# A change to a kernel

A Trainium2 kernel in raw Bass. Each change is traced through the code before it is run; then its result is given, and at the end why.

## The inputs

From the reference program:

~~~python
D_MODEL = 1024
BATCH = 1
SEQ = 256
DEPTH = 1
HEAD_DIM = 64
DIL_GROUPS = ((128, 1), (512, 4), (2048, 16))
DIL_HEADS_PER_GROUP = 4
DIL_HEADS = DIL_HEADS_PER_GROUP * len(DIL_GROUPS)
DIL_OUT = DIL_HEADS_PER_GROUP * HEAD_DIM
SB_HEADS = 8
SB_OUT = SB_HEADS * HEAD_DIM
ROPE_THETA = 500000.0
ROPE_DIMS = HEAD_DIM // 4
Q_BLOCK = 128
N_EXPERTS = 32
TOP_K = 4
D_EXPERT = D_MODEL
SWIGLU_ALPHA = 1.702
SWIGLU_LIMIT = 7.0
MOE_BLOCK = 256
NORM_EPS = 1e-6
NEG_INF = -1e30
IN_COLS = 3 * DIL_HEADS * HEAD_DIM + 3 * SB_HEADS * HEAD_DIM + 2 * D_MODEL
kernel_name = "hybrid_dilated_stickbreaking_moe_layer"
_drawn_inputs = setup_inputs
def setup_inputs(seed: int = 0) -> dict:
    key = jax.random.key(seed)
    ks = jax.random.split(key, 24)
    def normal(k, shape, scale):
        return jax.random.normal(k, shape, jnp.float32) * scale
    L, D, E, F = DEPTH, D_MODEL, N_EXPERTS, D_EXPERT
    positions = (jnp.arange(SEQ, dtype=jnp.int32)[None, :]
                 + jax.random.randint(ks[2], (BATCH, 1), 0, 4096, dtype=jnp.int32))
    return {
        "x": normal(ks[0], (BATCH, SEQ, D), 1.0),
        "c": normal(ks[1], (BATCH, D), 1.0),
        "positions": positions,
        "ada_w": normal(ks[3], (L, D, 6 * D), D ** -0.5),
        "ada_b": normal(ks[4], (L, 6 * D), 0.01),
        "norm_mix_pre": 1.0 + normal(ks[5], (L, D), 0.05),
        "norm_mix_post": 1.0 + normal(ks[6], (L, D), 0.05),
        "norm_ffn_pre": 1.0 + normal(ks[7], (L, D), 0.05),
        "norm_ffn_post": 1.0 + normal(ks[8], (L, D), 0.05),
        "w_in": normal(ks[9], (L, D, IN_COLS), D ** -0.5),
        "w_branch_a": normal(ks[10], (L, DIL_OUT, D), DIL_OUT ** -0.5),
        "w_branch_b": normal(ks[11], (L, SB_OUT, D), SB_OUT ** -0.5),
        "w_out": normal(ks[12], (L, D, D), D ** -0.5),
        "w_router": normal(ks[13], (L, D, E), D ** -0.5),
        "b_router": normal(ks[14], (L, E), 0.01),
        "w_up": normal(ks[15], (L, E, D, 2 * F), D ** -0.5),
        "b_up": normal(ks[16], (L, E, 2 * F), 0.01),
        "w_down": normal(ks[17], (L, E, F, D), F ** -0.5),
        "b_down": normal(ks[18], (L, E, D), 0.01),
    }
def setup_inputs(seed=0):
    import zlib
    import numpy as np
    out = dict(_drawn_inputs(seed))
    spreads = {}
    factors = {'b_up': 8.0, 'b_down': 8.0}
    for name, (base, spread) in spreads.items():
        noise = np.random.default_rng([zlib.crc32(name.encode()), seed]).standard_normal(out[name].shape)
        drawn = base * np.exp(spread * noise) if base else spread * noise
        out[name] = __import__('jax').numpy.asarray(drawn.astype(out[name].dtype))
    for name, factor in factors.items():
        out[name] = (out[name] * factor).astype(out[name].dtype)
    return out
~~~

## The kernel

This version passes the check below. Parts that the changes do not touch are left out, as marked.

~~~python
from contextlib import ExitStack
import numpy as np
import concourse.bass as bass
from concourse import mybir
ALU = mybir.AluOpType
ACT = mybir.ActivationFunctionType
F32 = mybir.dt.float32
I32 = mybir.dt.int32
AX_X = mybir.AxisListType.X
ds = bass.ds
P = 128
D = 1024
KT = D // P
T = 256
TT = T // P
HD = 64
NG, SLOTS = 3, 4
DIL_W = NG * SLOTS * HD
# ... lines 19 to 24 left out
GB = GA + D
HALF = 8
E = 32
# ... lines 28 to 32 left out
SCALE = HD ** -0.5
NEG = -1e30
CW = 512
RING = 6
PASSES = [[(4, 0)], [(2, 0)], [(1, 0)], [(1, 0), (4, 128)], [(1, 0), (2, 128)], [(1, 0), (1, 128)]]
# ... lines 38 to 51 stand in the diff
def constants():
    i = np.arange(P)
    c = np.zeros((P, C_W), np.float32)
    c[:, C_ID:C_ID + P] = np.eye(P)
    c[:, C_ONE:C_ONE + P] = 1.0
    c[:, C_LE:C_LE + P] = i[:, None] <= i[None, :]
    c[:, C_GE:C_GE + P] = i[:, None] >= i[None, :]
    c[:, C_ST:C_ST + P] = i[:, None] < i[None, :]
    c[:, C_NG:C_NG + P] = np.where(i[:, None] < i[None, :], 0.0, NEG)
    c[:, C_IOTA:C_IOTA + T] = np.arange(T)[None, :]
    at = C_MASK
    for tt in range(TT):
        for window, dil in ((128, 1), (512, 4), (2048, 16)):
            dist = (tt * P + i)[:, None] - np.arange((tt + 1) * P)[None, :]
            ok = (dist >= 0) & (dist <= window) & (dist % dil == 0)
            c[:, at:at + dist.shape[1]] = np.where(ok, 0.0, NEG)
            at += dist.shape[1]
    freq = (500000.0 ** (-(np.arange(HALF, dtype=np.float32) * 2.0 / (2 * HALF)))).astype(np.float32)
    c[:, C_FREQ:C_FREQ + HALF] = freq[None, :]
    c[:, C_EPS] = EPS
# ... lines 72 to 77 stand in the diff
    b = np.float32(np.round((2 * np.pi - float(a)) * 2.0 ** 20) / 2.0 ** 20)
    return float(a), float(b), float(np.float32(2 * np.pi - float(a) - float(b)))
class Units:
    def __init__(self, full, free):
        self.full, self.free, self.count, self.place = full, free, [0] * 8, {}
    def add(self, name, bank):
        self.place[name] = (bank, self.count[bank])
        self.count[bank] += 1
    def bank(self, name):
        return self.place[name][0]
    def wait_free(self, eng, name):
        b, n = self.place[name]
        if not isinstance(n, int) or n > 0:
            eng.wait_ge(self.free[b], n)
    def wait_full(self, eng, name):
        b, n = self.place[name]
        eng.wait_ge(self.full[b], n + 1)
    def wait_read(self, eng, name):
        b, n = self.place[name]
        eng.wait_ge(self.free[b], n + 1)
def layer_kernel(nc, a, out):
    ctx = ExitStack()
    with ctx:
# ... lines 101 to 105 left out
        cst = sb("cst", C_W)
        x_res = sb("x_res", TT * D)
        xn = sb("xn", TT * D)
        hT = sb("hT", KT * T)
# ... lines 110 to 112 left out
        grow = sb("grow", D)
        b_down_sb = sb("b_down_sb", D, rows=E)
        bup = sb("bup", CW)
        silu_rep = sb("silu_rep", KT * 32)
        w_router_sb = sb("w_router_sb", KT * E)
        cols = sb("cols", R_N)
        mod = sb("mod", 48)
        small = sb("small", 96)
# ... lines 121 to 123 left out
        b_router_sb = sb("b_router_sb", E, rows=1)
        cls_i = sb("cls_i", E + 1, I32)
        ident = cst[:, C_ID:C_ID + P]
        ones = cst[:, C_ONE:C_ONE + P]
        tri_le = cst[:, C_LE:C_LE + P]
# ... lines 129 to 133 left out
        def chunk(g, width=CW, kt=KT):
            return slot(g)[:, 0:kt * width].rearrange("p (k n) -> p k n", k=kt)
        x3 = x_res[:, :].rearrange("p (t d) -> p t d", t=TT)
        xn3 = xn[:, :].rearrange("p (t d) -> p t d", t=TT)
        hT3 = hT[:, :].rearrange("p (k t) -> p k t", k=KT)
        def region(at, shape):
            n = int(np.prod(shape))
            v = arena[:, at:at + n]
            if len(shape) == 2:
                v = v.rearrange("p (x y) -> p x y", x=shape[0])
            elif len(shape) == 3:
                v = v.rearrange("p (x y z) -> p x y z", x=shape[0], y=shape[1])
            return v
# ... lines 147 to 150 left out
        gates = region(10752, (16, T))
        sbw = region(10752, (10, TRI))
        prob = xn[:, 0:NG * P + NG * T]
        probT = region(8704, (NG, TRI))
        merged = region(0, (KT, T))
        brw = region(2048, (4, T))
        h2 = region(0, (TT, D))
        XT = region(2048, (KT, T))
        hid = region(4096, (2, 4 * CW // 2))
        hidT = region(6144, (2, D))
        Y = region(8192, (2, D))
        S = region(10240, (TT, T))
        Sg = region(10752, (2, TT * P))
        GT = region(11264, (2, T))
        GTg = {4: hT[:, 0:4 * T].rearrange("p (g t) -> p g t", g=4),
               2: hT[:, 4 * T:6 * T].rearrange("p (g t) -> p g t", g=2)}
        xw = region(11776, (8, T))
        pick = yaT[:, :].rearrange("p (c m) -> p c m", c=4)
        lg = region(13824, (8, TT * E))
        posm = region(14336, (TT, E + 1))
        gate = region(14336 + 2 * (E + 1), (TT, E + 1))
# ... lines 172 to 177 stand in the diff
        diag2 = region(2048, (D,))
        psum = ctx.enter_context(nc.psum_tensor("psum", [P, 8 * 512], F32))
        ps = [psum[:, b * 512:(b + 1) * 512] for b in range(8)]
        bank_full = [sem(f"bank_full{b}") for b in range(8)]
        bank_free = [sem(f"bank_free{b}") for b in range(8)]
        slot_full = [sem(f"slot_full{s}") for s in range(RING)]
        ld_cst, ld_rows, ld_x, ld_pos, ld_small = map(sem, (
            "ld_cst", "ld_rows", "ld_x", "ld_pos", "ld_small"))
# ... lines 186 to 191 left out
        dl_p, sig_ready, merged_ready, diag_ready, x1_ready = map(sem, (
            "dl_p", "sig_ready", "merged_ready", "diag_ready", "x1_ready"))
        x1n_ready, sel_ready, lexp_ready, lmax_ready, gate_ready = map(sem, (
            "x1n_ready", "sel_ready", "lexp_ready", "lmax_ready", "gate_ready"))
# ... lines 196 to 199 left out
        rms_ready, sq_ready = map(sem, (
            "rms_ready", "sq_ready"))
# ... lines 202 to 204 left out
        part_full, part_read, gt_zero = sem("part_full"), sem("part_read"), sem("gt_zero")
# ... lines 206 to 209 left out
        def add_chunk(name, src, kt=KT, width=CW):
            where[name] = len(front)
            front.append((src.rearrange("(k p) n -> p k n", p=P), kt, width))
        ada = a["ada_w"][0]
        w_in = a["w_in"][0]
        for m in range(4):
            add_chunk(f"ada{m}", ada[:, m * CW:(m + 1) * CW])
        for name, c0 in (("sbq", QB), ("sbk", KB), ("sbv", VB), ("qk0", 0), ("qk1", CW), ("qk2", 2 * CW), ("va0", VA)):
            add_chunk(name, w_in[:, c0:c0 + CW])
        add_chunk("va1", w_in[:, VA + CW:VA + DIL_W], KT, DIL_W - CW)
        for m in range(4):
# ... lines 221 to 230 stand in the diff
        un = Units(bank_full, bank_free)
        un.add("rows", 7)
        for q in range(4):
            un.add(f"hT{q}", q)
        for m in range(4):
            un.add(f"ar{m}", 4 + m % 2)
        un.add("ada_a", 7)
        rot = []
        for n in ("sbq0", "sbq1", "sbk0", "sbk1", "sbv0", "sbv1", "qk00", "qk01", "qk10", "qk11", "qk20", "qk21",
# ... lines 240 to 247 left out
        for i in range(SLOTS):
# ... lines 249 to 251 left out
            for g in range(NG):
# ... lines 253 to 258 left out
        for m in range(4, 10):
            un.add(f"ar{m}", 4 + m % 2)
        un.add("ada_b", 6)
        un.add("grow1a", 6)
        un.add("grow1b", 7)
        for dh in range(2):
            for tt in range(TT):
# ... lines 266 to 279 stand in the diff
            un.add(f"acc{b}", b)
        released = {}
        for name, unit in [(f"ada{m}", f"ar{m}") for m in range(12)] + [("sbq", "sbq1"), ("sbk", "sbk1"),
                           ("sbv", "sbv1"), ("qk0", "qk01"), ("qk1", "qk11"), ("qk2", "qk21"), ("va0", "va01"),
                           ("va1", "va1"), ("gate0", "g1"), ("gate1", "g3"), ("gate2", "g5"), ("gate3", "g7"),
                           ("wa", "br7"), ("wb", "br7"), ("wo0", "y10"), ("wo1", "y11")]:
            b, n = un.place[unit]
            released[name] = (bank_full[b], n + 1)
# ... lines 288 to 309 left out
        @block.sync
        def _(sp):
            rows = small_rows
            for r, name, count in ((R_C, "c", KT), (R_ADAB, "ada_b", 48), (R_G, "norm_mix_pre", KT),
# ... lines 314 to 320 stand in the diff
                    sp.wait_ge(*released[names[g - RING]])
                sp.dma_start(chunk(g, width, kt), src).then_inc(slot_full[g % RING], 16)
            def expert_chunks(e, first):
                for c in range(6):
                    if first:
                        sp.wait_ge(*released[names[NF + c - RING]])
                    elif c < 4:
                        sp.wait_ge(up_full, e * 4 - 3 + c)
                    else:
                        sp.wait_ge(dn_full, e * 2 - 1 + c - 4)
                    to, full, _ = expert_slot(e, c)
                    to = to.rearrange("p (k n) -> p k n", k=KT)
                    if c < 4:
                        src = a["w_up"][0][ds(e, 1), :, c * CW:(c + 1) * CW]
                        sp.dma_start(to, src.rearrange("e (k p) n -> p (e k) n", p=P)).then_inc(full, 16)
                        continue
                    src = a["w_down"][0][ds(e, 1), :, (c - 4) * CW:(c - 3) * CW]
                    src = src.rearrange("e (u h s f) n -> u h f (e s) n", u=2, h=2, s=SUB)
                    for u in range(2):
                        for h in range(2):
                            sp.dma_start(to[h * 64:(h + 1) * 64, u * SUB:(u + 1) * SUB, :],
# ... lines 342 to 345 left out
            for tt in range(TT):
                sp.wait_ge(out_ready, 2 * (tt + 1))
                sp.dma_start(out[0, tt * P:(tt + 1) * P, :], xn3[:, tt, :]).then_inc(stored, 16)
            sp.wait_ge(stored, 16 * TT)
        @block.tensor
        def _(pe):
            def arrived(name):
                g = where[name]
                pe.wait_ge(slot_full[g % RING], 16 * (g // RING + 1))
                return g
            def fill(name, steps):
                un.wait_free(pe, name)
                for s in steps:
                    ins = pe.matmul(s[0], s[1], s[2], start=s[3], stop=s[4], skip_group_check=True)
                ins.then_inc(bank_full[un.bank(name)], 1)
            def turn(name, pairs):
# ... lines 362 to 364 left out
                ins.then_inc(bank_full[un.bank(name)], 1)
            def bank(name):
                return ps[un.bank(name)]
            def tok_unit(name, w, tt, width=CW, col=0, last=True, first=True):
                o = bank(name)[:, col:col + width]
                return [(o, hT3[:, k, tt * P:(tt + 1) * P], w[:, k, 0:width], k == 0, k == KT - 1) for k in range(KT)]
            def chan_unit(name, w, m0):
                r = []
                for m in range(2):
                    c0 = (m0 + m) * P
# ... lines 375 to 381 stand in the diff
                    fill(name, [(bank(name)[32 * (k % 4):32 * (k % 4) + 32, :], silu_rep[:, k * 32:(k + 1) * 32],
# ... lines 383 to 394 stand in the diff
                    if n:
                        columns(n - 1, ms[n - 1])
                columns(len(ms) - 1, ms[-1]).then_inc(bank_full[un.bank(unit)], 1)
            pe.wait_ge(ld_cst, 16)
            pe.wait_ge(ld_rows, 96)
            turn("rows", [(bank("rows")[:, 0:R_N], small_rows[:, :], cst[0:R_N, C_ID:C_ID + R_N])])
            for q in range(4):
                if q == 0:
                    pe.wait_ge(xn_ready, 1)
# ... lines 404 to 416 stand in the diff
            def sb_head(h):
                r = slice(h % 2 * HD, h % 2 * HD + HD)
                return sbT[r, h // 2, :], sbT[r, 4 + h // 2, :]
            def sb_scores(h):
# ... lines 421 to 425 left out
                fill(f"z{h}", [(z[:, 0:T], k[:, 0:P], q, True, True),
                               (z[:, T:TRI], k[:, P:T], q[:, P:T], True, True)])
            def sb_sums(h):
# ... lines 429 to 431 left out
                fill(f"c{h}", [(c[:, 0:T], tri_ge, sp_[:, 0:T], True, False),
                               (c[:, P:T], ones, sp_[:, T:TRI], False, True),
                               (c[:, T:TRI], tri_ge, sp_[:, T:TRI], True, True)])
            def sb_out(h):
# ... lines 436 to 444 left out
                if h % 2:
                    ins.then_inc(bank_full[un.bank(name)], 1)
            dil = [("qk00", "qk0", 0), ("qk01", "qk0", 1), ("qk10", "qk1", 0), ("qk11", "qk1", 1),
                   ("qk20", "qk2", 0), ("qk21", "qk2", 1), ("va00", "va0", 0), ("va01", "va0", 1)]
            for h in range(SB_H + 2):
                if h < len(dil):
                    unit, cname, tt = dil[h]
# ... lines 452 to 476 left out
            for i in range(SLOTS):
# ... lines 478 to 501 left out
                for g in range(NG):
                    h = g * SLOTS + i
                    pe.matmul(o[:, 0:T], vtok[:, 0, h * HD:(h + 1) * HD], probT[:, g, 0:T],
                              start=(g == 0), stop=False, skip_group_check=True)
                    ins = pe.matmul(o[:, P:T], vtok[:, 1, h * HD:(h + 1) * HD], probT[:, g, T:TRI],
                                    start=False, stop=(g == NG - 1), skip_group_check=True)
                if i % 2:
                    ins.then_inc(bank_full[un.bank(name)], 1)
            ga_, gb_ = arrived("wa"), arrived("wb")
            wa, wb = chunk(ga_, D, 2), chunk(gb_, D, 4)
            for n in ("sbo0", "sbo1", "sbo2", "sbo3", "dlo0", "dlo1"):
                un.wait_read(pe, n)
            for m in range(KT):
                b = bank(f"br{m}")
                fill(f"br{m}", [(b[:, 0:T], wa[:, k, m * P:(m + 1) * P],
# ... lines 517 to 565 stand in the diff
                un.wait_free(pe, f"acc{b}")
                pe.matmul(ps[b][:, :], gT[0:E, tt * P:(tt + 1) * P], b_down_sb[:, dh * 512:(dh + 1) * 512],
                          start=True, stop=True, skip_group_check=True)
            for n in ("hb00", "hb01", "hb10", "hb11"):
                un.wait_read(pe, n)
            un.wait_read(pe, "grow2a")
            un.wait_read(pe, "grow2b")
            pe.wait_ge(cls_ready, 1)
            def gather(b, q, first, end):
                for i in range(2):
                    for tt in range(TT):
                        ins = pe.matmul(ps[b][:, i * T:i * T + end - first], h2[:, tt, (2 * q + i) * P:(2 * q + i + 1) * P],
                                        S[:, tt, first:end], start=(tt == 0), stop=(tt == 1), skip_group_check=True)
# ... lines 579 to 582 left out
            with pe.Fori(0, E) as e:
                cls = pe.value_load(cls_i[0:1, ds(e, 1)])
                def body(k):
# ... lines 586 to 607 left out
                    else:
                        pe.sem_inc(xe_full, 4)
# ... lines 610 to 660 left out
                    for p, (G, _) in enumerate(passes):
                        W = CW // G
                        for g in range(G):
                            for tt in range(TT):
                                gates_ = (GT[:, p, :] if G == 1 else GTg[G][:, g, :])[:, tt * P:(tt + 1) * P]
                                for d in range(2):
                                    ins = pe.matmul(ps[2 * tt + d][:, g * W:(g + 1) * W], gates_,
                                                    Y[:, p, d * W:(d + 1) * W],
                                                    start=False, stop=True, skip_group_check=True)
# ... lines 670 to 673 left out
                    if n_p == 1:
                        pe.sem_inc(part_full, 8)
                by_class(pe, cls, body)
        @block.scalar
        def _(act):
# ... lines 679 to 689 stand in the diff
                n_sq[0] += 1
                act.activation(junk, src, ACT.Square, accum_out=small[:, dst + tt:dst + tt + 1]).then_inc(sq_ready, 1)
                act.wait_ge(sq_ready, n_sq[0])
                act.activation(small[:, dst + tt:dst + tt + 1], small[:, dst + tt:dst + tt + 1], ACT.Sqrt,
                               scale=1.0 / D, bias=cst[:, C_EPS:C_EPS + 1]).then_inc(rms_ready, 1)
            act.wait_ge(ld_cst, 16)
            for tt in range(TT):
                root_mean_square(x3[:, tt, :], tt, 18, qk[:, tt, 0:D])
            un.wait_read(act, "rows")
            act.activation(small[:, 8:16], cols[:, R_C:R_C + KT], ACT.Exp, scale=-1.0).then_inc(ec_ready, 1)
            act.wait_ge(ang_ready, 1)
            act.activation(rope[:, 4 * 16:6 * 16], rope[:, 2 * 16:4 * 16], ACT.Sin).then_inc(rope_ready, 1)
            def copy_out(name, dst, src=None):
                un.wait_full(act, name)
                b = ps[un.bank(name)]
                ins = act.activation(dst, b[:, :] if src is None else src, ACT.Copy)
# ... lines 706 to 715 stand in the diff
                copy_out(f"sbk{m}", two(sbT[:, 4 + 2 * m:6 + 2 * m, :]))
            for tt in range(TT):
                copy_out(f"sbv{tt}", vtok[:, tt, DIL_W:DIL_W + SB_W])
            def sb_exp(h):
                act.wait_ge(sb_na, h + 1)
                act.activation(sbw[:, 2 + h % 2, :], sbw[:, h % 2, :], ACT.Exp).then_inc(sb_e, 1)
                act.wait_ge(sb_e, h + 1)
                act.activation(sbw[:, h % 2, :], sbw[:, 2 + h % 2, :], ACT.Ln, bias=1.0).then_inc(sb_ln, 1)
            def sb_weights(h):
                act.wait_ge(sb_l, h + 1)
                act.activation(sbw[:, 4 + h % 2, :], sbw[:, 8 + h % 2, :], ACT.Exp).then_inc(sb_w, 1)
            def sb_copy(p):
                copy_out(f"sbo{p}", ybT[:, p * T:(p + 1) * T], ps[un.bank(f"sbo{p}")][:, 0:T])
            dil = [("qk00", 0, 0), ("qk01", 1, 0), ("qk10", 0, 1), ("qk11", 1, 1), ("qk20", 0, 2), ("qk21", 1, 2),
                   ("va00", 0, 3), ("va01", 1, 3)]
            for h in range(SB_H + 2):
                if h < len(dil):
                    n, tt, c = dil[h]
                    dst = qk[:, tt, c * CW:(c + 1) * CW] if c < 3 else vtok[:, tt, 0:CW]
                    copy_out(n, dst)
# ... lines 736 to 743 left out
            for u in range(6):
                copy_out(f"qkT{u}", two(qkT[:, 2 * u:2 * u + 2, :]))
            def gate_copy(n):
                copy_out(f"g{n}", two(gates[:, 2 * n:2 * n + 2, :]))
            for i in range(SLOTS):
                act.wait_ge(dl_max, i + 1)
                act.activation(prob[:, 0:NG * P], prob[:, 0:NG * P], ACT.Exp, bias=small[:, 26:27], scale=SCALE,
                               accum_out=small[:, 28:29]).then_inc(dl_exp, 1)
                act.activation(prob[:, NG * P:], prob[:, NG * P:], ACT.Exp, bias=small[:, 27:28], scale=SCALE,
                               accum_out=small[:, 29:30]).then_inc(dl_exp, 1)
                gate_copy(2 * i)
                for g in range(NG):
                    copy_out(f"pT{i}{g}", probT[:, g, :], ps[un.bank(f"pT{i}{g}")][:, 0:TRI])
                gate_copy(2 * i + 1)
                if i % 2:
                    p = i // 2
                    copy_out(f"dlo{p}", yaT[:, p * T:(p + 1) * T], ps[un.bank(f"dlo{p}")][:, 0:T])
            un.wait_read(act, "g7")
# ... lines 762 to 789 stand in the diff
            act.wait_ge(cls_ready, 1)
            for q in range(4):
                act.wait_ge(xg_full, q + 1)
                rows_out(4 + q, q, 0, P).then_inc(xg_read, 1)
            act.wait_ge(gt_zero, 1)
            with act.Fori(0, E) as e:
                cls = act.value_load(cls_i[0:1, ds(e, 1)])
                def body(k):
# ... lines 798 to 811 left out
                    else:
                        act.wait_ge(xe_full, 4 * e + 4)
                        act.sem_inc(xe_read, 4)
# ... lines 815 to 822 left out
                    if n_p == 1:
                        act.wait_ge(sg_ready, 8 * e + 4)
                        act.sem_inc(sg_ready, 4)
# ... lines 826 to 830 left out
        def _(v):
            n_chain = [0]
            def link(ins):
                n_chain[0] += 1
                ins.then_inc(chain, 1)
                v.wait_ge(chain, n_chain[0])
            def rstd(dst, n):
                v.wait_ge(rms_ready, 2 * n)
                link(v.reciprocal(dst, dst))
            un.wait_full(v, "rows")
            ins = v.tensor_copy(cols[:, :], ps[7][:, 0:R_N])
            ins.then_inc(bank_free[7], 1)
# ... lines 843 to 847 left out
            v.sem_inc(xn_ready, 1)
# ... lines 849 to 856 left out
            v.wait_ge(ld_cst, 16)
# ... lines 858 to 866 left out
            for q, (quarter, add) in enumerate(((0.0, 0.0), (0.25, float(np.pi / 2)))):
                to = arg[:, q * n:(q + 1) * n]
# ... lines 869 to 876 left out
            v.sem_inc(ang_ready, 1)
            def mod_part(unit, m0, m1):
                un.wait_full(v, unit)
                ins = v.tensor_tensor(mod[:, m0:m1], ps[un.bank(unit)][:, 0:m1 - m0], cols[:, m0:m1], ALU.add)
                ins.then_inc(bank_free[un.bank(unit)], 1)
                un.wait_read(v, unit)
# ... lines 883 to 888 left out
            for q in range(4):
                un.wait_full(v, f"hT{q}")
# ... lines 891 to 894 left out
                ins.then_inc(bank_free[q], 1)
            def blocks(ap):
                return ap[:, 0:P], ap[:, T:TRI]
            def sb_first(h):
# ... lines 899 to 903 left out
                v.tensor_scalar(zs, z, SCALE, None, ALU.mult).then_inc(bank_free[un.bank(f"z{h}")], 1)
# ... lines 905 to 908 left out
            def sb_second(h):
# ... lines 910 to 915 left out
                v.sem_inc(sb_sp, 1)
            def sb_third(h):
# ... lines 918 to 920 left out
                ins.then_inc(bank_free[un.bank(f"c{h}")], 1)
# ... lines 922 to 925 left out
                v.sem_inc(sb_l, 1)
# ... lines 927 to 951 left out
            v.sem_inc(rot_done, 1)
            for i in range(SLOTS):
# ... lines 954 to 961 left out
                ins.then_inc(bank_free[2], 1)
# ... lines 963 to 966 left out
                ins.then_inc(bank_free[3], 1)
# ... lines 968 to 973 left out
                ins.then_inc(bank_free[4], 1)
# ... lines 975 to 977 left out
                v.sem_inc(dl_max, 1)
# ... lines 979 to 982 left out
                v.sem_inc(dl_p, 1)
            v.wait_ge(sig_ready, 4)
            for m in range(KT):
                un.wait_full(v, f"br{m}")
                b = ps[un.bank(f"br{m}")]
                v.tensor_tensor(brw[:, 2 * (m % 2), :], b[:, 0:T], gates[:, m, :], ALU.mult)
                ins = v.tensor_tensor(brw[:, 2 * (m % 2) + 1, :], b[:, T:2 * T], gates[:, KT + m, :], ALU.mult)
                ins.then_inc(bank_free[un.bank(f"br{m}")], 1)
                un.wait_read(v, f"br{m}")
                ins = v.tensor_tensor(merged[:, m, :], brw[:, 2 * (m % 2), :], brw[:, 2 * (m % 2) + 1, :], ALU.add)
            link(ins)
            v.sem_inc(merged_ready, 1)
            def diagonals(dst, m0, gain, wait=None):
                link(v.tensor_tensor(small[:, 80:88], mod[:, m0:m0 + KT],
                                     cols[:, R_G + gain * KT:R_G + (gain + 1) * KT], ALU.mult))
                for k in range(KT):
                    ins = v.tensor_scalar(dst[:, k * P:(k + 1) * P], ident, small[:, 80 + k:81 + k], None, ALU.mult)
                link(ins)
                v.sem_inc(diag_ready, 1)
            mod_part("ada_b", 16, 40)
# ... lines 1003 to 1012 stand in the diff
                    ins = v.scalar_tensor_tensor(out=w, in0=ps[un.bank(n_)][:, :], scalar=small[:, 38 + tt:39 + tt],
                                                 in1=grow[:, dh * 512:(dh + 1) * 512], op0=ALU.mult, op1=ALU.mult)
                    ins.then_inc(bank_free[un.bank(n_)], 1)
                    un.wait_read(v, n_)
# ... lines 1017 to 1027 stand in the diff
                    k = 2 * q + i
# ... lines 1029 to 1038 stand in the diff
            link(ins)
            link(v.tensor_scalar(small[:, 50:52], top[:, :, 0:1].rearrange("p a b -> p (a b)"), -1.0, None, ALU.mult))
            v.sem_inc(lmax_ready, 1)
            link(v.memset(top[:, :, TOPK:8], 3e38))
            for tt in range(TT):
                ins = v.match_replace(out=rest[:, tt * E:(tt + 1) * E], in_to_replace=top[:, tt, :],
                                      in_values=logit[:, tt * E:(tt + 1) * E], imm_value=-3e38)
            link(ins)
            link(v.tensor_tensor(sel, rest, logit, ALU.not_equal))
            v.sem_inc(sel_ready, 1)
            v.wait_ge(lexp_ready, 2)
            link(v.tensor_tensor(expl, expl, sel, ALU.mult))
            link(v.tensor_reduce(small[:, 52:54], expl.rearrange("p (t e) -> p t e", t=TT), AX_X, ALU.add))
            link(v.reciprocal(small[:, 54:56], small[:, 52:54]))
            link(v.memset(arena[:, 14336:14336 + 4 * (E + 1)], 0.0))
            link(v.memset(posm2, 0.0))
            for tt in range(TT):
                ins = v.tensor_scalar(gate[:, tt, 0:E], expl[:, tt * E:(tt + 1) * E], small[:, 54 + tt:55 + tt], None,
                                      ALU.mult)
            link(ins)
# ... lines 1059 to 1068 stand in the diff
                v.tensor_scalar(posm2[:, tt, 0:E], lg[:, 4, tt * E:(tt + 1) * E], -1.0 - P, None, ALU.add)
            link(v.memset(lg[:, 6, 0:E + 1], 0.0))
            for least in CLASS_FROM:
# ... lines 1072 to 1081 stand in the diff
                def gated(k):
                    for p, (G, t0) in enumerate(PASSES[k]):
                        slots = cst[:, {1: C_IOTA, 2: C_I64, 4: C_I32}[G]:][:, 0:P]
                        for tt in range(TT):
                            ins = v.tensor_scalar(Sg[:, p, tt * P:(tt + 1) * P], slots,
                                                  (posm2 if t0 else posm)[:, tt, ds(e, 1)],
                                                  gate[:, tt, ds(e, 1)], ALU.is_equal, ALU.mult)
                    ins.then_inc(s_ready, 1)
# ... lines 1090 to 1095 stand in the diff
                v.wait_ge(xg_full, 4 * e + 4)
                v.wait_ge(gt_full, e + 1)
                v.wait_ge(xe_full, 4 * e + 4)
                v.tensor_copy(pick, ident[:, ds(e * 4, 4)].rearrange("p (c m) -> p c m", m=1).broadcast_to(
                    [P, 4, P])).then_inc(pick_ready, 1)
                one_hot(e + 1, v.value_load(cls_i[0:1, ds(e + 1, 1)]))
                def body(k):
                    passes = PASSES[k]
                    n_p = len(passes)
                    def clamped(j):
                        c, p = j // n_p, j % n_p
                        last = p == n_p - 1
                        W = CW // passes[p][0]
# ... lines 1109 to 1115 left out
                    def finish(j):
# ... lines 1117 to 1119 left out
                        v.tensor_tensor(xw[:, 6 + j % 2, 0:h], xw[:, j % 2, 0:h], xw[:, 4 + j % 2, 0:h],
                                        ALU.mult).then_inc(m_ready, 1)
                        v.wait_ge(m_ready, 8 * e + j + 1)
                        to = hid[:, p, c // 2 * 2 * h:(c // 2 + 1) * 2 * h].rearrange("p (q c f) -> p q c f", c=2, f=64)
                        v.scalar_tensor_tensor(out=to[:, :, c % 2, :],
                                               in0=xw[:, 2 + j % 2, 0:h].rearrange("p (q f) -> p q f", f=64), scalar=1.0,
                                               in1=xw[:, 6 + j % 2, 0:h].rearrange("p (q f) -> p q f", f=64),
                                               op0=ALU.add, op1=ALU.mult).then_inc(act_ready, 1)
# ... lines 1128 to 1132 left out
                    if n_p == 1:
                        v.wait_ge(act_ready, 8 * e + 4)
                        for s_ in (g_ready, m_ready, act_ready):
                            v.sem_inc(s_, 4)
# ... lines 1137 to 1152 left out
                    if n_p == 1:
                        v.sem_inc(part_read, 8)
                by_class(v, cls, body)
            rstd(small[:, 46:48], 4)
            un.wait_read(v, "grow2a")
            un.wait_read(v, "grow2b")
            for tt in range(TT):
                for dh in range(2):
# ... lines 1161 to 1163 left out
                    v.tensor_tensor(w, w, x3[:, tt, dh * 512:(dh + 1) * 512], ALU.add).then_inc(out_ready, 1)
# ... lines 1165 to 1178 left out
~~~

## The check

Each version is built for the chip and then run in the instruction-level simulator with its race detector on. The run must end, and the outputs must be finite and agree with the reference within bounds. A version can fail by a data race, a semaphore race, a deadlock, NaN or inf, wrong values, a read of memory that it has not written, or a refusal by the build. The simulator fills memory that was never written with NaN and refuses most reads of bytes that still belong to an earlier tile.

## Change 1, to the kernel above

~~~diff
--- before.py
+++ after.py
@@ -38,14 +38,17 @@
 CLASS_FROM = [33, 65, 129, 161, 193]
 SUB = 4
 TRI = 384
-C_ID, C_ONE, C_LE, C_GE, C_ST, C_NG, C_IOTA = 0, 128, 256, 384, 512, 640, 768
+C_ID = 0
+C_EPS = C_ID + P
+C_SEL = C_EPS + 1
+C_FREQ = C_SEL + 1
+C_FIRST = C_FREQ + HALF
+C_ONE, C_LE, C_GE, C_ST, C_NG, C_IOTA = (C_FIRST + i * P for i in range(6))
 C_MASK = C_IOTA + T
-C_FREQ = C_MASK + NG * P + NG * T
-C_EPS = C_FREQ + HALF
-C_SEL = C_EPS + 1
-C_I32 = C_SEL + 1
+C_I32 = C_MASK + NG * P + NG * T
 C_I64 = C_I32 + P
-C_W = C_I64 + P
+C_STACK = C_I64 + P
+C_W = C_STACK + E
 R_ADAB, R_G = 0, 48
 R_C = R_G + 4 * KT
 R_N = R_C + KT
@@ -72,6 +75,7 @@
     c[:, C_SEL] = i % 32 == 0
     c[:, C_I32:C_I32 + P] = (i % 32)[None, :]
     c[:, C_I64:C_I64 + P] = (i % 64)[None, :]
+    c[:, C_STACK:C_STACK + E] = i[:, None] % E == np.arange(E)[None, :]
     return c
 def two_pi_parts():
     a = np.float32(6.28125)
@@ -172,6 +176,8 @@
         top = region(14336 + 4 * (E + 1), (TT, 8))
         posm2 = region(14336 + 4 * (E + 1) + 16, (TT, E + 1))
         gT = region(14592, (T,))
+        lpT = region(10240, (T,))
+        row2 = region(4096, (D,))
         def junk(tt):
             return arena[:, 8192 + tt * D:8192 + (tt + 1) * D]
         diag1 = hT[:, 0:D]
@@ -221,10 +227,10 @@
             add_chunk(f"gate{m}", w_in[:, GA + m * CW:GA + (m + 1) * CW])
         add_chunk("wa", a["w_branch_a"][0], 2, D)
         add_chunk("wb", a["w_branch_b"][0], 4, D)
+        add_chunk("wo0", a["w_out"][0][:, 0:CW])
         for m in range(4, 10):
             add_chunk(f"ada{m}", ada[:, m * CW:(m + 1) * CW])
-        for m in range(2):
-            add_chunk(f"wo{m}", a["w_out"][0][:, m * CW:(m + 1) * CW])
+        add_chunk("wo1", a["w_out"][0][:, CW:D])
         for m in range(10, 12):
             add_chunk(f"ada{m}", ada[:, m * CW:(m + 1) * CW])
         NF = len(front)
@@ -266,14 +272,15 @@
                 un.add(f"y{tt}{dh}", 2 * tt + dh)
         for q in range(4):
             un.add(f"h2T{q}", 4 + q)
-        un.add("logit", 0)
+        un.add("ar10", 0)
+        un.add("ar11", 1)
+        un.add("ada_c", 0)
+        un.add("lpart", 2)
+        un.add("logit", 3)
         for n, b in (("hb00", 4), ("hb01", 5), ("hb10", 6), ("hb11", 7)):
             un.add(n, b)
-        un.add("ar10", 2)
-        un.add("ar11", 3)
-        un.add("ada_c", 1)
         un.add("gateT", 2)
-        un.add("rank", 3)
+        un.add("rank", 1)
         un.add("grow2a", 4)
         un.add("grow2b", 5)
         for b in range(4):
@@ -314,7 +321,7 @@
                                    (R_G + KT, "norm_mix_post", KT), (R_G + 2 * KT, "norm_ffn_pre", KT),
                                    (R_G + 3 * KT, "norm_ffn_post", KT)):
                 sp.dma_start(rows[r:r + count, :], a[name][0].rearrange("(k p) -> k p", p=P)).then_inc(ld_rows, 16)
-            sp.dma_start(cst[:, :], a["cst"]).then_inc(ld_cst, 16)
+            sp.dma_start(cst[:, 0:C_FIRST], a["cst"][:, 0:C_FIRST]).then_inc(ld_cst, 16)
             sp.dma_start(x3, a["x"][0].rearrange("(t p) d -> p t d", p=P)).then_inc(ld_x, 16)
             for g, (src, kt, width) in enumerate(front):
                 if g >= RING:
@@ -375,7 +382,7 @@
                     r += [(bank(name)[:, m * T:(m + 1) * T], w[:, k, c0:c0 + P], hT3[:, k, :], k == 0, k == KT - 1)
                           for k in range(KT)]
                 return r
-            def ada_part(unit, ms):
+            def ada_part(unit, ms, rows_sb):
                 def rows(m):
                     name = f"ar{m}"
                     w = chunk(arrived(f"ada{m}"))
@@ -383,12 +390,13 @@
                                  w[:, k, :], k < 4, k >= 4) for k in range(KT)])
                 def columns(n, m):
                     un.wait_read(pe, f"ar{m}")
+                    if n == 0:
+                        un.wait_free(pe, unit)
                     for q in range(4):
                         ins = pe.matmul(bank(unit)[:, 4 * n + q:4 * n + q + 1],
-                                        grow[:, m % 2 * CW + q * P:m % 2 * CW + (q + 1) * P],
+                                        rows_sb[:, m % 2 * CW + q * P:m % 2 * CW + (q + 1) * P],
                                         cst[:, C_SEL:C_SEL + 1], start=True, stop=True, skip_group_check=True)
                     return ins
-                un.wait_free(pe, unit)
                 pe.wait_ge(silu_ready, 1)
                 for n, m in enumerate(ms):
                     rows(m)
@@ -404,13 +412,21 @@
                 turn(f"hT{q}", [(ps[q][:, i * T + tt * P:i * T + (tt + 1) * P],
                                  xn3[:, tt, (2 * q + i) * P:(2 * q + i + 1) * P], ident)
                                 for i in range(2) for tt in range(TT)])
-            ada_part("ada_a", range(4))
-            for q in range(4):
-                un.wait_read(pe, f"hT{q}")
+            ada_part("ada_a", range(4), grow)
             for n in ("sbq", "sbk"):
                 g = arrived(n)
                 for m in range(2):
-                    fill(f"{n}{m}", chan_unit(f"{n}{m}", chunk(g), 2 * m))
+                    steps = chan_unit(f"{n}{m}", chunk(g), 2 * m)
+                    if n == "sbq" and m == 0:
+                        un.wait_free(pe, "sbq0")
+                        for k in range(KT - 1):
+                            if k % 2 == 0:
+                                un.wait_read(pe, f"hT{k // 2}")
+                            pe.matmul(steps[k][0], steps[k][1], steps[k][2], start=k == 0, stop=False,
+                                      skip_group_check=True)
+                        steps = steps[KT - 1:]
+                    fill(f"{n}{m}", steps)
+            pe.wait_ge(ld_cst, 32)
             g = arrived("sbv")
             for tt in range(TT):
                 fill(f"sbv{tt}", tok_unit(f"sbv{tt}", chunk(g), tt))
@@ -517,49 +533,60 @@
                                         yaT[:, k * T:(k + 1) * T], k == 0, k == 1) for k in range(2)] +
                             [(b[:, T:2 * T], wb[:, k, m * P:(m + 1) * P],
                               ybT[:, k * T:(k + 1) * T], k == 0, k == 3) for k in range(4)])
-            ada_part("ada_b", range(4, 10))
+            def y_unit(tt, dh):
+                w = chunk(arrived(f"wo{dh}"))
+                n = f"y{tt}{dh}"
+                fill(n, [(bank(n)[:, :], merged[:, k, tt * P:(tt + 1) * P], w[:, k, :], k == 0, k == KT - 1)
+                         for k in range(KT)])
+            pe.wait_ge(merged_ready, 1)
+            y_unit(0, 0)
+            y_unit(1, 0)
+            ada_part("ada_b", range(4, 10), grow)
             def spread(unit, n, dg, half):
                 pe.wait_ge(diag_ready, n)
                 fill(unit, [(bank(unit)[:, :], ones, dg[:, half * 512:(half + 1) * 512], True, True)])
+            y_unit(0, 1)
             spread("grow1a", 1, diag1, 0)
             spread("grow1b", 1, diag1, 1)
-            pe.wait_ge(merged_ready, 1)
-            for dh in range(2):
-                g = arrived(f"wo{dh}")
-                for tt in range(TT):
-                    n = f"y{tt}{dh}"
-                    fill(n, [(bank(n)[:, :], merged[:, k, tt * P:(tt + 1) * P], chunk(g)[:, k, :],
-                                    k == 0, k == KT - 1) for k in range(KT)])
-            pe.wait_ge(x1n_ready, 1)
+            y_unit(1, 1)
+            ada_part("ada_c", range(10, 12), row2)
+            pe.wait_ge(x1n_ready, 2)
             for q in range(4):
                 turn(f"h2T{q}", [(ps[4 + q][:, i * T + tt * P:i * T + (tt + 1) * P],
                                   xn3[:, tt, (2 * q + i) * P:(2 * q + i + 1) * P], ident)
                                  for i in range(2) for tt in range(TT)])
-            for q in range(4):
-                un.wait_read(pe, f"h2T{q}")
             pe.wait_ge(ld_small, 64)
-            fill("logit", [s for tt in range(TT) for s in
-                           [(ps[0][:, tt * E:(tt + 1) * E], hT3[:, k, tt * P:(tt + 1) * P],
-                             w_router_sb[:, k * E:(k + 1) * E], k == 0, False) for k in range(KT)] +
-                           [(ps[0][:, tt * E:(tt + 1) * E], cst[0:1, C_ONE:C_ONE + P],
-                             b_router_sb[0:1, :], False, True)]])
-            for tt in range(TT):
+            un.wait_free(pe, "lpart")
+            for k in range(KT):
+                if k % 2 == 0:
+                    un.wait_read(pe, f"h2T{k // 2}")
+                ins = pe.matmul(ps[2][E * (k % 4):E * (k % 4 + 1), 0:T], w_router_sb[:, k * E:(k + 1) * E], hT3[:, k, :],
+                                start=k < 4, stop=k >= 4, skip_group_check=True)
+            ins.then_inc(bank_full[2], 1)
+            def turn_back(tt):
                 for hf in range(2):
                     n = f"hb{tt}{hf}"
                     turn(n, [(bank(n)[:, k * P:(k + 1) * P], hT3[:, 4 * hf + k, tt * P:(tt + 1) * P], ident)
                              for k in range(4)])
-            ada_part("ada_c", range(10, 12))
+            turn_back(0)
+            un.wait_read(pe, "lpart")
+            fill("logit", [s for tt in range(TT) for s in
+                           [(ps[3][:, tt * E:(tt + 1) * E], lpT[:, tt * P:(tt + 1) * P], cst[:, C_STACK:C_STACK + E],
+                             True, False),
+                            (ps[3][:, tt * E:(tt + 1) * E], cst[0:1, C_ONE:C_ONE + P], b_router_sb[0:1, :],
+                             False, True)]])
+            turn_back(1)
             pe.wait_ge(sel_ready, 1)
             sel = lg[:, 2, :]
-            fill("rank", [(ps[3][:, 0:E], tri_le, sel[:, 0:E], True, True),
-                          (ps[3][:, E:2 * E], ones, sel[:, 0:E], True, False),
-                          (ps[3][:, E:2 * E], tri_le, sel[:, E:2 * E], False, True),
-                          (ps[3][:, 2 * E:3 * E], ones, sel[:, 0:E], True, False),
-                          (ps[3][:, 2 * E:3 * E], ones, sel[:, E:2 * E], False, True)])
+            fill("rank", [(ps[1][:, 0:E], tri_le, sel[:, 0:E], True, True),
+                          (ps[1][:, E:2 * E], ones, sel[:, 0:E], True, False),
+                          (ps[1][:, E:2 * E], tri_le, sel[:, E:2 * E], False, True),
+                          (ps[1][:, 2 * E:3 * E], ones, sel[:, 0:E], True, False),
+                          (ps[1][:, 2 * E:3 * E], ones, sel[:, E:2 * E], False, True)])
+            spread("grow2a", 2, diag2, 0)
+            spread("grow2b", 2, diag2, 1)
             pe.wait_ge(gate_ready, 1)
             turn("gateT", [(ps[2][0:E, tt * P:(tt + 1) * P], gate[:, tt, 0:E], ident) for tt in range(TT)])
-            spread("grow2a", 2, diag2, 0)
-            spread("grow2b", 2, diag2, 1)
             un.wait_read(pe, "gateT")
             for b in range(4):
                 tt, dh = b // 2, b % 2
@@ -679,11 +706,6 @@
             for tt in range(TT):
                 act.dma_start(pos_i[:, tt:tt + 1], a["positions"][0, tt * P:(tt + 1) * P].rearrange(
                     "(p o) -> p o", o=1)).then_inc(ld_pos, 16)
-            act.dma_start(bup[:, :], a["b_up"][0].rearrange("e (c n) -> (e c) n", c=4)).then_inc(ld_small, 16)
-            act.dma_start(w_router_sb[:, :].rearrange("p (k n) -> p k n", k=KT),
-                          a["w_router"][0].rearrange("(k p) n -> p k n", p=P)).then_inc(ld_small, 16)
-            act.dma_start(b_router_sb[:, :], a["b_router"]).then_inc(ld_small, 16)
-            act.dma_start(b_down_sb[:, :], a["b_down"][0]).then_inc(ld_small, 16)
             act.wait_ge(ld_x, 16)
             n_sq = [0]
             def root_mean_square(src, tt, dst, junk):
@@ -706,10 +728,16 @@
                 ins.then_inc(bank_free[un.bank(name)], 1)
             def two(ap):
                 return ap.rearrange("p a b -> p (a b)")
-            def ada_rows(ms):
+            def ada_rows(ms, to):
                 for m in ms:
-                    copy_out(f"ar{m}", grow[:, m % 2 * CW:(m % 2 + 1) * CW])
-            ada_rows(range(4))
+                    copy_out(f"ar{m}", to[:, m % 2 * CW:(m % 2 + 1) * CW])
+            ada_rows(range(4), grow)
+            act.dma_start(cst[:, C_FIRST:], a["cst"][:, C_FIRST:]).then_inc(ld_cst, 16)
+            act.dma_start(bup[:, :], a["b_up"][0].rearrange("e (c n) -> (e c) n", c=4)).then_inc(ld_small, 16)
+            act.dma_start(w_router_sb[:, :].rearrange("p (k n) -> p k n", k=KT),
+                          a["w_router"][0].rearrange("(k p) n -> p k n", p=P)).then_inc(ld_small, 16)
+            act.dma_start(b_router_sb[:, :], a["b_router"]).then_inc(ld_small, 16)
+            act.dma_start(b_down_sb[:, :], a["b_down"][0]).then_inc(ld_small, 16)
             for m in range(2):
                 copy_out(f"sbq{m}", two(sbT[:, 2 * m:2 * m + 2, :]))
             for m in range(2):
@@ -762,28 +790,30 @@
             for q in range(4):
                 act.activation(two(gates[:, 4 * q:4 * q + 4, :]), two(gates[:, 4 * q:4 * q + 4, :]),
                                ACT.Sigmoid).then_inc(sig_ready, 1)
-            ada_rows(range(4, 10))
+            ada_rows(range(4, 10), grow)
             copy_out("grow1a", grow[:, 0:512])
             copy_out("grow1b", grow[:, 512:D])
             for tt in range(TT):
                 for dh in range(2):
                     un.wait_full(act, f"y{tt}{dh}")
                 root_mean_square(psum[:, 2 * tt * 512:(2 * tt + 2) * 512], tt, 38, junk(tt))
-            for tt in range(TT):
+                if tt == 1:
+                    ada_rows(range(10, 11), row2)
                 act.wait_ge(x1_ready, 2 * tt + 2)
                 root_mean_square(x3[:, tt, :], tt, 42, junk(tt))
+            ada_rows(range(11, 12), row2)
+            copy_out("lpart", lpT, ps[2][:, 0:T])
+            act.wait_ge(lmax_ready, 1)
+            for tt in range(TT):
+                act.activation(lg[:, 1, tt * E:(tt + 1) * E], lg[:, 0, tt * E:(tt + 1) * E], ACT.Exp,
+                               bias=small[:, 50 + tt:51 + tt]).then_inc(lexp_ready, 1)
             for tt in range(TT):
                 for hf in range(2):
                     copy_out(f"hb{tt}{hf}", h2[:, tt, hf * 512:(hf + 1) * 512])
-            ada_rows(range(10, 12))
-            act.wait_ge(lmax_ready, 1)
-            for tt in range(TT):
-                act.activation(lg[:, 1, tt * E:(tt + 1) * E], lg[:, 0, tt * E:(tt + 1) * E], ACT.Exp,
-                               bias=small[:, 50 + tt:51 + tt]).then_inc(lexp_ready, 1)
-            copy_out("gateT", gT[0:E, :], ps[un.bank("gateT")][0:E, 0:T])
             act.wait_ge(x1_ready, 4)
             copy_out("grow2a", grow[:, 0:512])
             copy_out("grow2b", grow[:, 512:D])
+            copy_out("gateT", gT[0:E, :], ps[un.bank("gateT")][0:E, 0:T])
             def rows_out(b, q, first, end):
                 return act.activation(XT[:, 2 * q:2 * q + 2, first:end],
                                       ps[b][:, :].rearrange("p (i t) -> p i t", i=2)[:, :, 0:end - first], ACT.Copy)
@@ -1003,10 +1033,11 @@
             un.wait_full(v, "g7")
             diagonals(diag1, 16, 1)
             scale_cols(72, 32, 2)
-            rstd(small[:, 38:40], 2)
             un.wait_read(v, "grow1a")
             un.wait_read(v, "grow1b")
             for tt in range(TT):
+                v.wait_ge(rms_ready, 3 + 2 * tt)
+                link(v.reciprocal(small[:, 38 + tt:39 + tt], small[:, 38 + tt:39 + tt]))
                 for dh in range(2):
                     n_ = f"y{tt}{dh}"
                     w = xn3[:, tt, dh * 512:(dh + 1) * 512]
@@ -1017,11 +1048,10 @@
                     r = x3[:, tt, dh * 512:(dh + 1) * 512]
                     link(v.tensor_tensor(r, r, w, ALU.add))
                     v.sem_inc(x1_ready, 1)
-            rstd(small[:, 42:44], 3)
-            for tt in range(TT):
-                ins = v.tensor_scalar(xn3[:, tt, :], x3[:, tt, :], small[:, 42 + tt:43 + tt], None, ALU.mult)
-            link(ins)
-            v.sem_inc(x1n_ready, 1)
+                v.wait_ge(rms_ready, 4 + 2 * tt)
+                link(v.reciprocal(small[:, 42 + tt:43 + tt], small[:, 42 + tt:43 + tt]))
+                v.tensor_scalar(xn3[:, tt, :], x3[:, tt, :], small[:, 42 + tt:43 + tt], None,
+                                ALU.mult).then_inc(x1n_ready, 1)
             for q in range(4):
                 un.wait_full(v, f"h2T{q}")
                 for i in range(2):
@@ -1029,10 +1059,12 @@
                     ins = v.tensor_scalar(hT3[:, k, :], ps[4 + q][:, i * T:(i + 1) * T], small[:, 72 + k:73 + k],
                                           mod[:, 24 + k:25 + k], ALU.mult, ALU.add)
                 ins.then_inc(bank_free[4 + q], 1)
+            mod_part("ada_c", 40, 48)
+            diagonals(diag2, 40, 3)
             un.wait_full(v, "logit")
             logit, expl, sel, rest = lg[:, 0, :], lg[:, 1, :], lg[:, 2, :], lg[:, 3, :]
-            ins = v.tensor_copy(logit, ps[0][:, 0:TT * E])
-            ins.then_inc(bank_free[0], 1)
+            ins = v.tensor_copy(logit, ps[3][:, 0:TT * E])
+            ins.then_inc(bank_free[3], 1)
             un.wait_read(v, "logit")
             for tt in range(TT):
                 ins = v.max(top[:, tt, :], logit[:, tt * E:(tt + 1) * E])
@@ -1059,10 +1091,10 @@
             v.sem_inc(gate_ready, 1)
             un.wait_full(v, "rank")
             for tt in range(TT):
-                ins = v.tensor_tensor(lg[:, 4, tt * E:(tt + 1) * E], ps[3][:, tt * E:(tt + 1) * E],
+                ins = v.tensor_tensor(lg[:, 4, tt * E:(tt + 1) * E], ps[1][:, tt * E:(tt + 1) * E],
                                       sel[:, tt * E:(tt + 1) * E], ALU.mult)
-            ins = v.tensor_copy(lg[:, 5, 0:E], ps[3][:, 2 * E:3 * E])
-            ins.then_inc(bank_free[3], 1)
+            ins = v.tensor_copy(lg[:, 5, 0:E], ps[1][:, 2 * E:3 * E])
+            ins.then_inc(bank_free[1], 1)
             un.wait_read(v, "rank")
             for tt in range(TT):
                 v.tensor_scalar(posm[:, tt, 0:E], lg[:, 4, tt * E:(tt + 1) * E], -1.0, None, ALU.add)
@@ -1072,10 +1104,6 @@
                 link(v.scalar_tensor_tensor(out=lg[:, 6, 0:E], in0=lg[:, 5, 0:E], scalar=least - 0.5,
                                             in1=lg[:, 6, 0:E], op0=ALU.is_ge, op1=ALU.add))
             v.tensor_copy(cls_i[:, :], lg[:, 6, 0:E + 1]).then_inc(cls_ready, 1)
-            mod_part("ada_c", 40, 48)
-            diagonals(diag2, 40, 3)
-            un.wait_full(v, "hb11")
-            v.memset(hT[:, 0:6 * T], 0.0).then_inc(gt_zero, 1)
             def one_hot(e, cls):
                 for tt in range(TT):
                     ins = v.tensor_scalar(S[:, tt, :], iota, posm[:, tt, ds(e, 1)], None, ALU.is_equal)
@@ -1090,6 +1118,8 @@
                 by_class(v, cls, gated)
             v.wait_ge(cls_ready, 1)
             one_hot(0, v.value_load(cls_i[0:1, 0:1]))
+            un.wait_full(v, "hb11")
+            v.memset(hT[:, 0:6 * T], 0.0).then_inc(gt_zero, 1)
             v.wait_ge(ld_small, 64)
             with v.Fori(0, E) as e:
                 cls = v.value_load(cls_i[0:1, ds(e, 1)])
~~~

### Trace

1. The diff in order.
   - `C_*`: offsets reordered, with `C_STACK` (E columns) added and filled.
   - `lpT` at arena 10240..10496 and `row2` at 4096..5120 are new.
   - `front`: `wo0` goes before ada4..9, `wo1` after.
   - Units: ar10 on bank 0, ar11 on 1, ada_c on 0, lpart on 2, logit on 3, rank on 1.
   - `cst` load split over SP and ACT; small loads moved behind `ada_rows(range(4), grow)`.
   - PE: `ada_part` takes `rows_sb` and defers `wait_free`; sbq0 starts early; y units are interleaved; the router is computed transposed, then stacked; grow2 moves before gateT.
   - ACT: root-mean-square order, `row2` rows, `lpart` copy, exp before the hb copies, gateT last.
   - Vector: per-tt reciprocals, `x1n_ready` twice, ada_c and diag2 earlier, memset of hT later.

2. Constants. C_ID=0, C_EPS=128, C_SEL=129, C_FREQ=130, C_FIRST=138, so the first DMA covers exactly ident, eps, sel and freq. C_IOTA=778, C_MASK=1034, C_I32=2186, C_I64=2314, C_STACK=2442, C_W=2474. No columns overlap. `rows`, the hT turns, ada columns and the Sqrt bias stay below 138. `pe.wait_ge(ld_cst, 32)` stands before sbv and hence before `tri_ge`, `ones` and all scores. Vector masks follow score units on `bank_full`, so they are ordered too. Lines 849 to 856 and 858 to 866 are left out; an early read of another constant there cannot be tested.

3. Can the wait for 16 on `ld_cst` mix the two DMAs? ACT itself waits for 16 before it issues the second. It also passes `ang_ready`, which Vector raises after its own wait for 16, and ar0..3, which PE fills after its wait. Every wait for 16 therefore precedes the second increment, and only the PE wait for 32 needs both.

4. Space. Growth is 32 fp32, 128 bytes per partition. Known words: cst 2474, x_res/xn/hT 6144, grow 1024, b_down 1024, bup 512, silu 256, router 256, cols/mod/small 232, b_router/cls 65. A ring of 6*4096 gives 24576, an arena ending at 14848, and yaT/ybT about 1536: near 52947 of 53248 (the Trainium skill's SBUF page: about 208 KiB usable). `rope` adds at least 96. Allocations are partly left out, so the total cannot be formed. This is a residual risk of a refusal, not a finding.

5. Ring. With wo0 at i: ada4..9 are i+1..i+6, wo1 is i+7, ada10 i+8, ada11 i+9, NF=i+10. ada9 waits for wo0's release (y10 full), and PE runs y10 before ada_b. wo1 waits for ar4, ada10 for ar5, ada11 for ar6. wo0 waits for gate0. The first expert chunks wait for ada7, ada8, ada9, wo1, ada10, ada11, all issued without help from experts. No cycle.

6. Does each bank's unit order equal issue order? Bank 0: y00, ar10, ada_c, acc0. Bank 1: y01, ar11, rank, acc1. Bank 2: y10, lpart, gateT, acc2. Bank 3: y11, logit, acc3. Bank 4: ar4/6/8, h2T0, hb00, grow2a. Bank 5: ar5/7/9, h2T1, hb01, grow2b. Bank 6: ada_b, grow1a, h2T2, hb10. Bank 7: grow1b, h2T3, hb11. PE issues them in that order per bank. Readers increment the matching `bank_free`: rank on 1, logit on 3, ada_c through `mod_part` on 0, lpart through `copy_out` on 2.

7. `ada_part` for ada_c: rows(10) waits for y00 read, rows(11) for y01 read. columns(0,10) waits for ar10 read, then `wait_free` of ada_c is that same count. At the old position that wait would have preceded rows(10) and blocked; the move to `n == 0` closes it. columns(1,11) waits for ar11 read, which ACT gives after x1_ready 4.

8. Cycle test. ACT tt=0: y square and root, rms_ready 3; Vector waits for 3, gives x1_ready 2; ACT gives 4; Vector normalises. tt=1: ACT gives 5, copies ar10, waits for x1_ready 4; Vector waits for 5, then 6. ar10 needs only y00 free, from Vector's tt=0. ACT then copies ar11, PE ends ada_c and takes x1n_ready 2. Final `rstd(...,4)` waits for 8, unchanged. It progresses.

9. Early sbq0. k=0,2,4,6 wait for hT0..3 read, so hT3[k] is written before use. `steps[7:]` holds k=7 of block 0, then block 1's eight. `start` is true only at k=0 of each block, and block 1 starts after block 0 ends.

10. lpart. Eight matmuls write partitions 32*(k%4)..+32, columns 0..255; k<4 start and k>=4 accumulate. The Trainium skill's PSUM page says the start clears the bank only in the written quadrants, so four open groups do not disturb each other. All 128 partitions of `lpT` are written. The stack product sums rows e, e+32, e+64, e+96, and one K=1 matmul adds the bias. Each tt finishes its group before the next start. The values are the same logits, summed in another order.

11. SBUF reuse. `row2` is written after y11 is full, when attention data is past use; `hid` comes after ada_c. `lpT` begins where junk(1) ends, and S overwrites it only after logit full. `diag2` at 2048..3072 follows brw; XT waits behind PE's wait for grow2a/b. `h2` aliases `merged`, but ACT has seen y11 full. `grow` is overwritten by grow2a after x1_ready 4.

12. Late sequence. ACT: lpart, wait lmax, exp, hb copies, grow2, gateT. PE: hb0x, logit, hb1x, rank, grow2, gateT. logit needs only lpart read and y11 free; hb units need only h2T read; grow2a needs hb00 copied, after lmax, which comes from logit. diag_ready 2 precedes logit on Vector. No cycle. The memset of hT waits for hb11 full, after lpart on PE, and ACT still waits for `gt_zero` before its expert loop.

13. Per-tt statistics: reciprocals touch column 38+tt or 42+tt after its own count, while ACT writes other columns. `x1n_ready` sits on each writing instruction and PE waits for 2.

14. Weighing: the riskiest new access is ada_c's reuse of bank 0 after ar10, closed by `un.wait_read(pe, f"ar{m}")` and the deferred `wait_free`. Left over are the space total and hidden early constant reads. No printed line shows a fault, so the forecast is that it passes.

Verdict before the run: it passes the check (chance of passing: 84 in 100).

### Result

The version passed the check.

## Why change 1 passed

A near version deadlocked:

~~~text
DeadlockException: Deadlock detected!
simulate(): machine quiescent with 29 timeline(s) still parked — deadlock:
  core 0 I-1094: parked on SemWait { wait: SyncWait { sync_type: semaphore, id: 108, ant_name: Some("bank_free0"), wait_mode: sem_ge_imm, wait_value: Some(22), wait_reg: None }, receive_overhead_ns: 12 }
  core 0 I-119: parked on SemWait { wait: SyncWait { sync_type: semaphore, id: 100, ant_name: Some("bank_full0"), wait_mode: sem_ge_imm, wait_value: Some(22), wait_reg: None }, receive_overhead_ns: 0 }
[cut]
~~~

From that version to this one:

~~~diff
--- before.py
+++ after.py
@@ -391,4 +391,6 @@
                 def columns(n, m):
                     un.wait_read(pe, f"ar{m}")
+                    if n == 0:
+                        un.wait_free(pe, unit)
                     for q in range(4):
                         ins = pe.matmul(bank(unit)[:, 4 * n + q:4 * n + q + 1],
@@ -396,5 +398,4 @@
                                         cst[:, C_SEL:C_SEL + 1], start=True, stop=True, skip_group_check=True)
                     return ins
-                un.wait_free(pe, unit)
                 pe.wait_ge(silu_ready, 1)
                 for n, m in enumerate(ms):
~~~

The easiest place to break is bank 0. The change adds `un.add("ar10", 0)` and then `un.add("ada_c", 0)`, so the free count that admits ada_c includes the read of ar10. That read follows `rows(10)` on PE.

In this version `columns` first runs `un.wait_read(pe, f"ar{m}")` and only then, at `n == 0`, `un.wait_free(pe, unit)`. For bank 0 both waits ask for the same count, and ar10 is already filled, so ACT's copy meets them.

The near version had `un.wait_free(pe, unit)` ahead of the loop. PE then waited for ar10 to be read before filling it, while ACT's `copy_out` waited for ar10 to be full. The message fits: `bank_free0` at 22 is the free wait of the unit with index 22, and `bank_full0` at 22 is the full wait of the unit with index 21. With ada_c directly after ar10, the pair is likely PE and ACT; the message names no engines.

ada_a (bank 7) and ada_b (bank 6) share no bank with their row units on 4 and 5. The old ada_c on bank 1, with ar10 and ar11 on 2 and 3, did not either, which protected the early wait in the kernel before. The rule comes from the code of `Units`: the n-th unit of a bank waits for n earlier reads.

The trace in hindsight. The forecast was right. Step 7 decided it: the deferred `wait_free` asks for the count that `wait_read` of ar10 has already met, and at the old position it would have blocked `rows(10)`. The near run shows just that block. The layout, ring distances, bank orders, `rms_ready` counts and known words of SBUF all recount as written. Step 2 left open early constant reads in left-out lines, and step 4 a total with left-out allocations; the pass settles both for the build and simulator. A run on a chip is not run.

To carry over. When units of a counted PSUM bank are reassigned, check that no wait for a unit's turn is issued on the engine before it fills the earlier unit of that bank, especially where a helper waits ahead of its own inner fills.
